# A change to a kernel

A Trainium2 kernel in Tile. Each change is traced through the code before it is run; then its result is given, and at the end why.

## The inputs

From the reference program:

~~~python
D_MODEL = 1024
BATCH = 1
SEQ = 512
DEPTH = 2
SB_HEADS = 4
SB_HEAD_DIM = 128
SB_WIDTH = SB_HEADS * SB_HEAD_DIM
SB_BLOCK = 128
SSM_D_INNER = 3 * D_MODEL // 2
SSM_HEAD_DIM = 64
SSM_HEADS = SSM_D_INNER // SSM_HEAD_DIM
SSM_GROUPS = 8
SSM_STATE = 128
SSM_CONV = 4
SSM_CHUNK = 128
SSM_CONV_DIM = SSM_D_INNER + 2 * SSM_GROUPS * SSM_STATE
FFN_HIDDEN = 2816
NORM_EPS = 1e-6
DT_MIN = 1e-3
DT_MAX = 1e-1
IN_WIDTH = 3 * SB_WIDTH + SSM_D_INNER + SSM_CONV_DIM + SSM_HEADS + 2 * D_MODEL
IN_SPLITS = (
    SB_WIDTH,
    2 * SB_WIDTH,
    3 * SB_WIDTH,
    3 * SB_WIDTH + SSM_D_INNER,
    3 * SB_WIDTH + SSM_D_INNER + SSM_CONV_DIM,
    3 * SB_WIDTH + SSM_D_INNER + SSM_CONV_DIM + SSM_HEADS,
    3 * SB_WIDTH + SSM_D_INNER + SSM_CONV_DIM + SSM_HEADS + D_MODEL,
)
kernel_name = "hybrid_stickbreaking_mamba2_macaron"
_drawn_inputs = setup_inputs
def setup_inputs(seed: int = 0) -> dict:
    key = jax.random.key(seed)
    ks = jax.random.split(key, 24)
    def dense(k, shape, fan_in):
        return jax.random.normal(k, shape, jnp.float32) * (fan_in ** -0.5)
    def gain(k, width):
        return 1.0 + 0.02 * jax.random.normal(k, (DEPTH, width), jnp.float32)
    dt = jnp.exp(jax.random.uniform(ks[8], (DEPTH, SSM_HEADS), jnp.float32,
                                    minval=math.log(DT_MIN), maxval=math.log(DT_MAX)))
    dt_bias = dt + jnp.log(-jnp.expm1(-dt))
    a_log = jnp.log(jax.random.uniform(ks[9], (DEPTH, SSM_HEADS), jnp.float32, minval=1.0, maxval=16.0))
    return {
        "x": jax.random.normal(ks[0], (BATCH, SEQ, D_MODEL), jnp.float32),
        "ffn1_norm": gain(ks[1], D_MODEL),
        "ffn1_w_up": dense(ks[2], (DEPTH, D_MODEL, 2 * FFN_HIDDEN), D_MODEL),
        "ffn1_w_down": dense(ks[3], (DEPTH, FFN_HIDDEN, D_MODEL), FFN_HIDDEN),
        "mix_norm": gain(ks[4], D_MODEL),
        "w_in": dense(ks[5], (DEPTH, D_MODEL, IN_WIDTH), D_MODEL),
        "conv_w": dense(ks[6], (DEPTH, SSM_CONV, SSM_CONV_DIM), SSM_CONV),
        "conv_b": 0.02 * jax.random.normal(ks[7], (DEPTH, SSM_CONV_DIM), jnp.float32),
        "dt_bias": dt_bias,
        "a_log": a_log,
        "d_skip": 1.0 + 0.02 * jax.random.normal(ks[10], (DEPTH, SSM_HEADS), jnp.float32),
        "ssm_norm": gain(ks[11], SSM_D_INNER),
        "w_branch_sb": dense(ks[12], (DEPTH, SB_WIDTH, D_MODEL), SB_WIDTH),
        "w_branch_ssm": dense(ks[13], (DEPTH, SSM_D_INNER, D_MODEL), SSM_D_INNER),
        "w_out": dense(ks[14], (DEPTH, D_MODEL, D_MODEL), D_MODEL),
        "ffn2_norm": gain(ks[15], D_MODEL),
        "ffn2_w_up": dense(ks[16], (DEPTH, D_MODEL, 2 * FFN_HIDDEN), D_MODEL),
        "ffn2_w_down": dense(ks[17], (DEPTH, FFN_HIDDEN, D_MODEL), FFN_HIDDEN),
        "final_norm": 1.0 + 0.02 * jax.random.normal(ks[18], (D_MODEL,), jnp.float32),
    }
def setup_inputs(seed=0):
    import zlib
    import numpy as np
    out = dict(_drawn_inputs(seed))
    spreads = {}
    factors = {'ffn1_norm': 4.034,
     'conv_b': 2.958,
     'd_skip': 7.104,
     'ssm_norm': 4.299,
     'ffn2_norm': 5.583,
     'final_norm': 2.906}
    for name, (base, spread) in spreads.items():
        noise = np.random.default_rng([zlib.crc32(name.encode()), seed]).standard_normal(out[name].shape)
        drawn = base * np.exp(spread * noise) if base else spread * noise
        out[name] = __import__('jax').numpy.asarray(drawn.astype(out[name].dtype))
    for name, factor in factors.items():
        out[name] = (out[name] * factor).astype(out[name].dtype)
    return out
~~~

## The kernel

This version passes the check below. Parts that the changes do not touch are left out, as marked.

~~~python
# ... lines 1 to 4 stand in the diff
from concourse.masks import make_identity
F32 = mybir.dt.float32
F32R = mybir.dt.float32r
I32 = mybir.dt.int32
AF = mybir.ActivationFunctionType
ALU = mybir.AluOpType
PSUM = bass.MemoryType.PSUM
DRAM = bass.MemoryType.DRAM
ENGINES = {mybir.EngineType.PE, mybir.EngineType.Activation, mybir.EngineType.DVE, mybir.EngineType.Pool}
P = 128
SEQ = 512
NT = SEQ // P
DM = 1024
KB = DM // P
DEPTH = 2
SBH = 4
SBW = SBH * P
DIN = 1536
GROUPS = 8
HPG = 3
HD = 64
GW = HPG * HD
HEADS = GROUPS * HPG
FFN = 2816
# ... lines 29 to 33 left out
KCONV = 4
OFF_Q, OFF_K, OFF_V = 0, SBW, 2 * SBW
OFF_Z = 3 * SBW
OFF_X = OFF_Z + DIN
OFF_B = OFF_X + DIN
OFF_C = OFF_B + GROUPS * P
OFF_DT = OFF_C + GROUPS * P
OFF_GS = OFF_DT + HEADS
OFF_GM = OFF_GS + DM
G_FFN1, G_MIX, G_FFN2, G_FIN = 0, 8, 16, 24
G_SSM = 32
G_DTB = 44
# ... lines 46 to 62 stand in the diff
        a, b = 2 * p * GW, (2 * p + 1) * GW
        rows += list(range(a, a + P)) + list(range(b, b + P))
# ... lines 65 to 73 stand in the diff
    return 6 if (layer, f) == (0, 1) else 2
def unit_order(layer):
    def ffn(f):
        for s, (j0, j1) in enumerate(SLICES):
            for j in range(j0, j1):
                if j < pairs_from(layer, f):
                    yield (layer, f, "gate", j), KB
                    yield (layer, f, "up", j), KB
                elif j % 2 == 0:
                    for part in SEVEN:
                        yield (layer, f, "pair", j, part), KB
            for m in OUT_ORDER:
                yield (layer, f, "down", s, m), j1 - j0
# ... lines 87 to 100 stand in the diff
        yield (layer, "bssm", m, 0), 6
        yield (layer, "bssm", m, 1), 6
        if i + 2 < KB:
            yield (layer, "bsb", MERGE_ORDER[i + 2]), SBH
    for m in OUT_ORDER:
        yield (layer, "out", m), KB
    yield from ffn(2)
def all_units():
    table, off = {}, 0
    for layer in range(DEPTH):
        for key, n in unit_order(layer):
            table[key] = (off, n)
            if "pair" not in key or key[-1] in STORED:
                off += n * P * P
    return table, off
class Builder:
# ... lines 117 to 119 left out
    ROOM = 3
    def __init__(self, ctx, tc, xT, wflat, par, taps, out):
        self.tc, self.nc = tc, tc.nc
        self.ctx = ctx
        self.xT, self.wflat, self.par, self.taps, self.out = xT, wflat, par, taps, out
        self.units, _ = all_units()
        self.keys = list(self.units)
        self.pos = 0
        self.raw, self.loaded = [], []
# ... lines 129 to 131 left out
        self.sums, self.early, self.summed = {}, {}, 0
        for i, key in enumerate(self.keys):
# ... lines 134 to 141 left out
    def t(self, pool, shape, tag, dtype=F32, bufs=None):
        return pool.tile(list(shape), dtype, tag=tag, name=self.name(tag), bufs=bufs)
    def tables(self, logs):
        if logs and not self.logs:
            self.nc.scalar.preload_act_table_set("natural_log_exp_and_others")
        self.logs = logs
    def spawn(self, gen, wait=0):
        self.side.append([gen, wait])
    def tick(self):
        for task in list(self.side):
            task[1] -= 1
            if task[1] <= 0:
                try:
                    task[1] = next(task[0])
                except StopIteration:
                    self.side.remove(task)
# ... lines 158 to 160 left out
    def take(self, tag):
        while not self.room[tag]:
            yield 1
        self.room[tag] -= 1
        return self.t(self.mp, [P, SEQ], tag, bufs=self.ROOM)
    def give(self, *tags):
        for tag in tags:
            self.room[tag] += 1
# ... lines 169 to 171 left out
    def fetch(self, i):
        key = self.keys[i]
        raw = None
        if "pair" not in key or key[-1] in ("11", "12", "22"):
            raw = self.t(self.wraw, [P, KB * P], "wraw")
# ... lines 177 to 180 left out
        for key in self.early.get(i, ()):
            raw = self.t(self.sx, [P, KB * P], key[-1], bufs=2)
            self.nc.sync.dma_start(raw, self.stored(key[:-1] + ("s1",)))
            self.spawn(self.onto(key, raw), 9)
    def onto(self, key, raw):
        src = self.stored(key[:-1] + ("22" if key[-1] == "s1" else "11",))
        self.nc.gpsimd.dma_start(raw, src, accum_op=ALU.add)
        self.sums[key] = raw
        yield 1
    def add(self, key):
        base = key[:-1]
        if key[-1] == "s2":
            r = self.sums[key] = self.t(self.sx, [P, KB * P], "s2", bufs=1)
            a, b = self.sums[base + ("s1",)], self.sums.pop(base + ("11",))
        else:
            r = a = self.sums[base + ("s2",)]
            b = self.sums.pop(base + ("12",))
        self.nc.vector.tensor_tensor(r, a, b, op=ALU.add)
        yield 1
    def convert(self, i):
        nc = self.nc
        key = self.keys[i]
        n = self.units[key][1] * P
        raw, self.raw[i] = self.raw[i], None
        if key[-1] in ("s1", "s3"):
            raw = self.sums[key] if key[-1] == "s1" else self.sums.pop(key)
        elif key[-1] in ("s2", "s4"):
            raw = self.sums[key[:-1] + ("s2",)]
# ... lines 209 to 228 left out
    def unit(self, *key, ahead=True):
        assert self.keys[self.pos] == key, (self.keys[self.pos], key)
        if ahead:
            self.ahead()
        w = self.loaded[self.pos]
        assert w is not None, key
        self.loaded[self.pos] = None
        self.pos += 1
        return w
    def mm3(self, ps, a, b, start, stop, **kw):
        mm = self.nc.tensor.matmul
        mm(ps, a[0], b[0], start=start, stop=False, **kw)
        mm(ps, a[1], b[0], start=False, stop=False, **kw)
        mm(ps, a[0], b[1], start=False, stop=stop, **kw)
    def dense(self, ps, w, rhs, k0, k1, start=True, stop=True, each=None, base=None):
        for k in range(k0, k1):
            ks = slice((k - (k0 if base is None else base)) * P, (k - (k0 if base is None else base) + 1) * P)
# ... lines 246 to 250 left out
        ps = self.t(self.pmm, [P, SEQ], "mm")
        self.dense(ps, self.unit(*key), rhs, 0, self.units[key][1])
        return ps
    def project(self, *key, swap=False, aside=False):
        ps = self.t(self.pa, [P, SEQ], "pa") if aside else self.t(self.pmm, [P, SEQ], "mm")
        w, normed = self.unit(*key), self.normed
        if swap and not normed and self.scaled_blocks >= KB // 2:
            new = []
            each = self.swapped(new)
            for _ in range(len(self.hx)):
                next(each)
            self.dense(ps, w, self.h, 0, KB, each=each)
            self.h, self.normed = new, True
        else:
            self.dense(ps, w, self.h, 0, KB)
        return ps, normed
# ... lines 267 to 282 left out
    def combine(self, k, gain):
# ... lines 284 to 296 left out
        two = []
# ... lines 298 to 306 left out
    def open_norm(self, tiles, gain):
        self.tt, self.normed, self.scaled_blocks = tiles, False, 0
        self.spawn(self.scale_blocks(gain))
    def split(self, parts, src, scale=None):
        hi, lo = parts
        if scale is None:
            self.nc.scalar.copy(hi, src)
        else:
            self.nc.scalar.activation(hi, src, AF.Copy, scale=scale)
        yield 1
        if scale is None:
            self.nc.vector.tensor_tensor(lo, src, hi.bitcast(F32), op=ALU.subtract)
        else:
            self.nc.vector.scalar_tensor_tensor(lo, src, scale, hi.bitcast(F32), op0=ALU.mult, op1=ALU.subtract)
    def pair(self, pool, tags, shape=(P, SEQ)):
        return tuple(self.t(pool, shape, tag, F32R) for tag in tags)
# ... lines 323 to 336 stand in the diff
        nc, n = self.nc, 2 * P
        raws, w = self.raw, []
        self.raw, self.loaded = [None, None], [None, None]
        for _ in raws:
            w.append((self.t(self.wsp, [P, KB * P], "whi", F32R), self.t(self.wsp, [P, KB * P], "wlo", F32R)))
        ps = [self.t(self.pa, [P, SEQ], "pa") for _ in raws]
        for k in range(KB):
            for i, (raw, (hi, lo)) in enumerate(zip(raws, w)):
                if k % 2 == 0:
                    cs = slice(k * P, k * P + n)
                    nc.scalar.copy(hi[:, cs], raw[:, cs])
                    nc.vector.tensor_tensor(lo[:, cs], raw[:, cs], hi[:, cs].bitcast(F32), op=ALU.subtract)
                if i == 0:
                    for _ in self.norm_split(k, gain):
                        pass
            ks, h = slice(k * P, k * P + P), self.h[k]
            for a, b in ((0, 0), (1, 0), (0, 1)):
                for p, parts in zip(ps, w):
                    nc.tensor.matmul(p, parts[a][:, ks], h[b], start=k + a + b == 0, stop=k == KB - 1 and b == 1)
# ... lines 356 to 362 left out
    def consts(self):
# ... lines 364 to 373 left out
        with self.tc.tile_pool(name="cst_tmp", bufs=1, reuse_waits="tile") as tp:
# ... lines 375 to 385 left out
        for _ in range(3):
# ... lines 387 to 395 left out
        nc.scalar.activation(hi, x, AF.Copy, scale=gain[:, m:m + 1])
# ... lines 397 to 399 left out
    def norm_square(self, m):
# ... lines 401 to 405 left out
        sq = self.tt[m] if self.pos <= 8 else self.t(self.nrm, [P, SEQ], "sq")
        nc.scalar.activation(sq, x, AF.Square)
        yield 1
        nc.vector.tensor_tensor(self.acc, self.acc, sq, op=ALU.add)
# ... lines 410 to 412 left out
        ps = self.t(self.ptr, [P, SEQ], "pt")
        nc.tensor.matmul(ps, self.ones, self.acc, start=True, stop=True)
# ... lines 415 to 417 left out
        nc.scalar.activation(y, ps, AF.Ln, scale=1.0 / DM, bias=self.eps)
        nc.scalar.activation(y, y, AF.Exp, scale=-0.5)
        nc.scalar.activation(v, ps, AF.Identity, scale=1.0 / DM, bias=self.eps)
# ... lines 421 to 425 left out
    def scaled(self, r, ps, scale=None):
        nc = self.nc
        while self.rs is None:
            yield 1
        if scale is None:
            nc.vector.tensor_tensor(r, ps, self.rs, op=ALU.mult)
        else:
            nc.vector.scalar_tensor_tensor(r, ps, scale, self.rs, op0=ALU.mult, op1=ALU.mult)
# ... lines 434 to 451 left out
    def pair_of_blocks(self, base, fp, two):
# ... lines 453 to 458 left out
        def product(ps, part, rhs, cols, start):
            hi, lo = self.unit(*base, part)
            for j in range(2):
                for k in range(n):
                    ks = slice((j * n + k) * P, (j * n + k + 1) * P)
# ... lines 464 to 501 left out
        assert None not in self.diff
# ... lines 503 to 538 left out
    def ending(self, base, act, n, fp):
# ... lines 540 to 542 left out
        def block(m, ps, cols):
# ... lines 544 to 546 left out
            sq = self.t(fp, [P, SEQ], "g", bufs=4)[:, :half]
# ... lines 548 to 553 left out
            acc = self.acc[:, cols]
# ... lines 555 to 583 left out
        for h in range(2):
            cols = slice(h * half, (h + 1) * half)
            for i, m in enumerate(blocks):
# ... lines 587 to 591 left out
                for k in range(n):
                    ks = slice(k * P, (k + 1) * P)
# ... lines 594 to 599 left out
        while half not in squares:
# ... lines 601 to 603 left out
    def ffn(self, layer, f, gain, gain_next):
        tc = self.tc
        with tc.tile_pool(name=f"act{layer}{f}", bufs=8, reuse_waits="tile") as ap, \
                tc.tile_pool(name=f"sx{layer}{f}", bufs=2, reuse_waits="tile") as self.sx, \
                tc.tile_pool(name=f"ffn{layer}{f}", bufs=3, reuse_waits="tile") as fp:
            self.gated = {}
            for s, (j0, j1) in enumerate(SLICES):
                act = []
                last = s == len(SLICES) - 1
                for j in range(j0, j1):
                    if j % 2 == 0:
                        two = self.pair(ap, ("act", "act"), (P, 2 * SEQ))
# ... lines 616 to 653 left out
    def dt_stage(self, layer, ps):
        nc, mp = self.nc, self.mp
# ... lines 656 to 665 left out
        nc.scalar.activation(u, u, AF.Exp, scale=-1.0)
# ... lines 667 to 684 left out
        nc.vector.tensor_tensor_scan(cum, restart.rearrange("p c t -> p (c t)"), adt, 0.0,
                                     op0=ALU.mult, op1=ALU.add)
# ... lines 687 to 691 left out
        for c in range(NT):
            cs = slice(c * P, (c + 1) * P)
            nc.scalar.activation(pack[b[3], cs], cum[b[3], cs], AF.Exp, scale=-1.0,
                                 bias=cum[b[3], (c + 1) * P - 1:(c + 1) * P])
        ec = self.t(mp, [32, NT], "ec", bufs=1)
# ... lines 697 to 699 left out
        ec_d = self.t(self.dr, [HEADS, NT], "ec_d")
        nc.sync.dma_start(ec_d, ec[0:HEADS, :])
        self.ecb = self.t(mp, [P, HEADS, NT], "ecb", bufs=1)
        nc.sync.dma_start(self.ecb, ec_d.partition_broadcast(P))
        yield 3
        nc.vector.tensor_tensor(pack[b[3]], pack[b[3]], dt[b[3]], op=ALU.mult)
# ... lines 706 to 712 stand in the diff
    def transposed(self, src, n=NT):
        pt = self.t(self.ptr, [P, SEQ], "pt")
        for c in range(n):
            cs = slice(c * P, (c + 1) * P)
            self.nc.tensor.transpose(pt[:, cs], src[:, cs], self.ident)
# ... lines 718 to 743 stand in the diff
    def attention(self, h, parts):
        nc, mp = self.nc, self.mp
        while self.attention_on or "k" not in parts:
            yield 1
# ... lines 748 to 755 stand in the diff
            js, qs = slice(j * P, (j + 1) * P), slice(j * P, SEQ)
            while not self.scratch_free:
                yield 1
            slot = bufs[j] = self.scratch_free.pop(0)
            e = self.scratch[:, slot, :n]
            pz = pzs[j] = self.t(self.pa, [P, SEQ], "pa")
            self.mm3(pz[:, :n], (k[0][:, js], k[1][:, js]), (q[0][:, qs], q[1][:, qs]), True, True)
            yield 1 if n < 300 else 2
            self.tables(True)
            nc.scalar.activation(e, pz[:, :n], AF.Abs)
            nc.scalar.activation(e, e, AF.Exp, scale=-1.0)
            nc.scalar.activation(e, e, AF.Ln, bias=1.0)
            yield 2 if n < 300 else 3
            nc.vector.scalar_tensor_tensor(e, pz[:, :n], 0.0, e, op0=ALU.max, op1=ALU.add)
# ... lines 770 to 778 stand in the diff
                yield 1
            pz = pzs[j]
            for i in reversed(range(j, NT)):
                lhs = self.ntri if i == j else self.nones
                for part in sps[i]:
                    nc.tensor.matmul(pz[:, (i - j) * P:n], lhs, part, start=False,
                                     stop=(i == j and part is sps[i][1]), skip_group_check=True)
            yield 1 if n < 300 else 2
            w = self.scratch[:, bufs[j], :n]
            nc.scalar.activation(w, pz[:, :n], AF.Exp)
            yield 1
            self.causal(w[:, :P], ALU.is_gt)
            yield 1
            two = self.pair(mp, [("bT", "cT", "btok", "dec")[j]] * 2, (P, n))
            yield from self.split(two, w)
            self.scratch_free.append(bufs[j])
            ws[j] = two
# ... lines 796 to 798 left out
        self.spawn(weights(3))
        self.spawn(weights(2))
        while 3 not in ws:
            yield 1
        self.spawn(scores(1))
        self.spawn(weights(1))
        while 2 not in ws:
            yield 1
        self.spawn(scores(0))
        self.spawn(weights(0))
        while 0 not in sps:
# ... lines 810 to 888 stand in the diff
        decs, xdts, xws, states = {}, {}, {}, {}
        finished = []
        def heads(ap):
            return ap.rearrange("p (h d) -> p h d", d=HD)
        def wide(ap):
            return ap.unsqueeze(2).to_broadcast([P, HPG, HD])
        def col(band, c):
            return tok[:, c, 32 * band + h0:32 * band + h0 + HPG]
        def span(c):
# ... lines 898 to 904 stand in the diff
            xdts[c] = self.t(mp, [P, HPG, HD], "xdt")
            nc.gpsimd.tensor_tensor(xdts[c], x, wide(col(0, c)), op=ALU.mult)
            for i in range(HPG):
                nc.scalar.activation(dec[:, i, :], cumb[:, i, span(c)], AF.Relu, scale=-1.0,
                                     bias=tok[:, c, 32 + h0 + i:33 + h0 + i])
            nc.scalar.activation(dec, dec, AF.Exp, scale=-1.0)
# ... lines 911 to 913 left out
            nc.gpsimd.tensor_tensor(heads(y[:, c, :]), x, wide(par[:, G_D + h0:G_D + h0 + HPG]), op=ALU.mult)
        def inner(c):
            pc = self.t(self.ptr, [P, SEQ], "pt")
            pu = pc[:, P:P + GW]
            nc.tensor.matmul(pc[:, :P], bt[:, span(c)], ct[:, span(c)], start=True, stop=True)
            if c < NT - 1:
                nc.tensor.matmul(pu, btok[:, c, :], xws[c].rearrange("p h d -> p (h d)"), start=True, stop=True)
                new = states[c] = self.t(mp, [P, GW], "state")
                if c:
                    nc.vector.tensor_tensor(heads(new), heads(states[c - 1]), wide(self.ecb[:, h0:h0 + HPG, c]),
# ... lines 924 to 928 left out
            elif c < NT - 1:
                nc.vector.tensor_tensor(states[c], pu, states[c], op=ALU.add)
        def outer(c):
# ... lines 932 to 934 left out
            if c:
                nc.tensor.matmul(py[:, GW:2 * GW], ct[:, span(c)], states[c - 1], start=True, stop=True)
            yield 2
            yc = y[:, c, :]
            nc.vector.tensor_tensor(yc, py[:, :GW], yc, op=ALU.add)
            if c:
                t1 = self.t(mp, [P, GW], "t1")
                nc.vector.tensor_tensor(heads(t1), heads(py[:, GW:2 * GW]), wide(col(2, c)), op=ALU.mult)
                yield 1
# ... lines 944 to 952 stand in the diff
            finished.append(c)
        self.spawn(prepare(0))
        yield 3
        self.spawn(inner(0))
        self.spawn(prepare(1))
        for c in range(NT):
            yield self.PITCH
            if c < NT - 1:
                self.spawn(inner(c + 1))
            self.spawn(outer(c))
            if c + 2 < NT:
                self.spawn(prepare(c + 2), 1)
            elif c + 2 == NT and g < GROUPS - 1:
                yield 1
# ... lines 967 to 979 stand in the diff
        side = slice(HD * (g % 2), HD * (g % 2) + HD)
        nc.vector.tensor_tensor(yn, y[:, :, :P], rstd.unsqueeze(2).to_broadcast([P, NT, P]), op=ALU.mult)
        for c in range(NT):
            nc.scalar.activation(tail[:, c, side], y[:, c, P:], AF.Copy, scale=rstd[:, c:c + 1])
        self.ssd_on = False
        todo = [(yn, 3 * (g // 2) + g % 2)]
        if g % 2:
            todo.append((tail, 3 * (g // 2) + 2))
        for src, blk in todo:
            yield 3
            pt = self.transposed(src.rearrange("p c d -> p (c d)")).rearrange("p c d -> p (c d)")
            if src is yn:
                self.give("raw")
            yield 1
            gain = par[:, G_SSM + blk:G_SSM + blk + 1]
            hi, lo = self.pair(self.yt, ("yt", "yt"))
            nc.scalar.activation(hi, pt, AF.Copy, scale=gain)
            yield 1
            nc.vector.scalar_tensor_tensor(lo, pt, gain, hi.bitcast(F32), op0=ALU.mult, op1=ALU.subtract)
            self.y_ssm[blk] = (hi, lo)
        self.groups_left -= 1
    def sigma(self, ps, r, spill=None):
        yield 1
        self.tables(False)
        self.nc.scalar.activation(r, ps, AF.Tanh, scale=0.5)
# ... lines 1005 to 1010 left out
        while r.name not in self.gated:
            yield 1
        self.nc.vector.scalar_tensor_tensor(r, r, 1.0, ps, op0=ALU.add, op1=ALU.mult)
    def merge(self, ps, gs, gm, mg):
        yield from self.gated_part(ps, gm)
        self.nc.vector.tensor_tensor(gs, gs, gm, op=ALU.add)
        yield 1
        two = self.pair(mg, ("mhi", "mlo"))
# ... lines 1019 to 1022 left out
        self.nc.vector.scalar_tensor_tensor(x, ps, 0.5, x, op0=ALU.mult, op1=ALU.add)
        yield from self.x_final(m, gain)
    def mixer(self, layer):
        nc, tc = self.nc, self.tc
        self.y_sb, self.y_ssm = [], [None] * (DIN // P)
# ... lines 1028 to 1032 left out
        for i in range(4):
            while i == 3 and self.scaled_blocks < KB // 2:
                self.tick()
            first.append(self.project(layer, *order[i], swap=i == 3, aside=i < 2))
        xd, self.xd = self.xd, None
        self.xpool.__exit__(None, None, None)
        with ExitStack() as mix:
            enter = mix.enter_context
            branches = ExitStack()
            self.yo = branches.enter_context(
                tc.tile_pool(name=f"yo{layer}", bufs=SBH, side="right", reuse_waits="tile"))
            self.yt = branches.enter_context(
                tc.tile_pool(name=f"yt{layer}", bufs=24, side="right", reuse_waits="tile"))
            gp = enter(tc.tile_pool(name=f"gates{layer}", bufs=2, reuse_waits="tile"))
            gates, self.gated = {}, {}
            self.gd = self.t(self.dr, [2 * EARLY, P, SEQ], "gd")
            def open_gate(t, m):
                ps, _ = self.project(layer, t, m)
                r = self.t(gp, [P, SEQ], t)
                self.spawn(self.sigma(ps, r, self.gd[2 * m + (t == "gm")] if m < EARLY else None))
                return r
            def branch_sb(m):
                self.spawn(self.gated_part(self.product(self.y_sb, layer, "bsb", m), gates[m][0]))
# ... lines 1056 to 1067 stand in the diff
                    if t == "k":
                        self.spawn(self.attention(h, parts[h]), 8 + h if h < 2 else 0)
                self.conv = self.t(self.mp, [P, NCONV], "conv", bufs=1)
# ... lines 1071 to 1084 stand in the diff
            with tc.tile_pool(name=f"mg{layer}", bufs=KB, reuse_waits="tile") as mg, \
                    tc.tile_pool(name=f"gr{layer}", bufs=2, reuse_waits="tile") as gr:
                self.merged = []
                def refill(i):
                    m = MERGE_ORDER[i]
                    gates[m] = [self.t((gp, gr)[i // 2 % 2], [P, SEQ], t) for t in ("gs", "gm")]
                    for r, src in zip(gates[m], self.gd[2 * m:2 * m + 2]):
                        nc.sync.dma_start(r, src)
                        self.gated[r.name] = True
                def merge(i, ps):
                    yield from self.merge(ps, *gates.pop(MERGE_ORDER[i]), mg)
# ... lines 1096 to 1099 left out
                for i, m in enumerate(MERGE_ORDER):
                    ps = self.t(self.pmm, [P, SEQ], "mm")
                    self.dense(ps, self.unit(layer, "bssm", m, 0), self.y_ssm, 0, 6, stop=False)
                    self.dense(ps, self.unit(layer, "bssm", m, 1), self.y_ssm, 6, 12, start=False)
# ... lines 1104 to 1127 left out
    def build(self):
        nc, tc, enter = self.nc, self.tc, self.ctx.enter_context
        self.cst = enter(tc.tile_pool(name="cst", bufs=1))
        self.nrm = enter(tc.tile_pool(name="nrm", bufs=1))
        self.hp = enter(tc.tile_pool(name="hp", bufs=KB))
        self.wraw = enter(tc.tile_pool(name="wraw", bufs=3))
        self.wsp = enter(tc.tile_pool(name="wsp", bufs=3))
        self.dr = enter(tc.tile_pool(name="dr", bufs=2, space=DRAM))
        self.pmm = enter(tc.tile_pool(name="pmm", bufs=4, space=PSUM))
        self.pa = enter(tc.tile_pool(name="pa", bufs=2, space=PSUM))
        self.ptr = enter(tc.tile_pool(name="ptr", bufs=2, space=PSUM))
# ... lines 1139 to 1146 left out
        for _ in range(8):
# ... lines 1148 to 1152 left out
        for layer in range(DEPTH):
# ... lines 1154 to 1162 left out
def decoder(tc, xT, wflat, par, taps, out):
    with ExitStack() as ctx:
        with tc.manual_schedule(engines=ENGINES):
            Builder(ctx, tc, xT, wflat, par, taps, out).build()
def lay_out(inputs):
    import numpy as np
    a = {k: np.asarray(v) for k, v in inputs.items()}
    table, total = all_units()
    flat = np.empty(total, np.float32)
    rows = ssm_rows()
    for layer in range(DEPTH):
        w_in = a["w_in"][layer]
# ... lines 1175 to 1181 stand in the diff
                if key[-1] not in STORED:
                    continue
                r0, c0 = {"11": (0, 0), "12": (DM // 2, 0), "s1": (0, FFN), "22": (DM // 2, FFN)}[key[-1]]
                c0 += key[3] * P
                w = a[f"ffn{key[1]}_w_up"][layer][r0:r0 + DM // 2]
                blk = np.concatenate([w[:, c0:c0 + P], w[:, c0 + P:c0 + 2 * P]])
            elif kind in ("gate", "up"):
                w = a[f"ffn{key[1]}_w_up"][layer]
                c0 = key[3] * P + (FFN if kind == "up" else 0)
                blk = w[:, c0:c0 + P]
            elif kind == "down":
                j0, j1 = SLICES[key[3]]
# ... lines 1194 to 1204 stand in the diff
            elif kind == "bsb":
                blk = a["w_branch_sb"][layer][:, key[2] * P:(key[2] + 1) * P]
            elif kind == "bssm":
                r0 = key[3] * 6 * P
                blk = w_ssm[r0:r0 + 6 * P, key[2] * P:(key[2] + 1) * P]
            else:
                rows_out = [k * P + r for k in MERGE_ORDER for r in range(P)]
                blk = a["w_out"][layer][rows_out, key[2] * P:(key[2] + 1) * P]
            off, _ = table[key]
            dst = flat[off:off + n * P * P].reshape(P, n, P)
            dst[...] = blk.reshape(n, P, P).transpose(1, 0, 2)
    par = np.zeros((DEPTH, P, NPAR), np.float32)
    taps = np.zeros((DEPTH, P, NCONV), np.float32)
    for layer in range(DEPTH):
        p = par[layer]
        p[:, G_FFN1:G_FFN1 + KB] = a["ffn1_norm"][layer].reshape(KB, P).T
        p[:, G_MIX:G_MIX + KB] = a["mix_norm"][layer].reshape(KB, P).T
        p[:, G_FFN2:G_FFN2 + KB] = a["ffn2_norm"][layer].reshape(KB, P).T
# ... lines 1223 to 1239 stand in the diff
        p[:, G_D:G_D + HEADS] = a["d_skip"][layer]
    xT = np.ascontiguousarray(a["x"][0].T).reshape(KB, P, SEQ)
    return {"xT": xT, "wflat": flat, "par": par, "taps": taps}
def kernel(**inputs):
    import numpy as _np
    import concourse.bacc as _bacc
    import concourse.tile as _tile
    from concourse import mybir as _mybir
    from concourse.bass_utils import run_bass_kernel_spmd as _run
    nc = _bacc.Bacc("TRN2", target_bir_lowering=False, num_devices=1)
    arrays, args = {}, []
    for name, a in lay_out(inputs).items():
        a = _np.ascontiguousarray(a)
        arrays[f"in_{name}_dram"] = a
        args.append(nc.dram_tensor(f"in_{name}_dram", a.shape, _mybir.dt.from_np(a.dtype), kind="ExternalInput").ap())
    out = nc.dram_tensor("out_0_dram", (KB, P, SEQ), _mybir.dt.float32, kind="ExternalOutput").ap()
# ... lines 1256 to 1260 left out
~~~

## The check

Each version is built for the chip and then run in the instruction-level simulator with its race detector on. The run must end, and the outputs must be finite and agree with the reference within bounds. A version can fail by a data race, a semaphore race, a deadlock, NaN or inf, wrong values, a read of memory that it has not written, or a refusal by the build. The simulator fills memory that was never written with NaN and refuses most reads of bytes that still belong to an earlier tile. Tile gives a tile its slot at its first write; tiles of one tag take their slots in the order in which the code first writes them, while other ready work may be reordered; a deadlock over slots is found when the kernel is built.

## Change 1, to the kernel above

~~~diff
--- before.py
+++ after.py
@@ -1,4 +1,5 @@
 from contextlib import ExitStack
+from functools import partial
 import concourse.bass as bass
 import concourse.tile as tile
 from concourse import mybir
@@ -46,17 +47,37 @@
 G_ALOG = G_DTB + 1
 G_D = G_ALOG + 1
 NPAR = G_D + HEADS
-GROUP_ORDER = (3, 4, 0, 1, 2)
 EARLY = 6
-GATE_AT = {1: "gs", 3: "gm"}
 MERGE_ORDER = tuple(range(EARLY, KB)) + tuple(range(EARLY))
 OUT_ORDER = tuple(i // 2 + KB // 2 * (i % 2) for i in range(KB))
-NCONV = GROUPS * 4 * (KCONV + 1)
-def group_cols(g):
-    x0, z0 = OFF_X + g * GW, OFF_Z + g * GW
-    b0, c0 = OFF_B + g * P, OFF_C + g * P
-    return (list(range(x0, x0 + GW)) + list(range(z0, z0 + GW))
-            + list(range(b0, b0 + P)) + list(range(c0, c0 + P)))
+TAPS = KCONV + 1
+NCONV = (DIN // P + 2 * GROUPS) * TAPS
+def group_steps():
+    gates = iter([(t, m) for m in range(EARLY) for t in ("gs", "gm")])
+    for p in range(GROUPS // 2):
+        a, b = 2 * p, 2 * p + 1
+        if p == 0:
+            steps = [("z", p), ("b", a), 1, ("c", a), ("x", 0), 1, ("x", 1), ("x", 2), 1, ("b", b), ("c", b), 1]
+        else:
+            steps = [("b", a), ("c", a), 1, ("x", 3 * p), ("x", 3 * p + 1), ("z", p), ("x", 3 * p + 2), p < 3,
+                     ("b", b), ("c", b), p < 2, p < 2]
+            if p == 3:
+                steps[2] = 0
+        for step in steps:
+            if step in (0, 1):
+                if step:
+                    yield next(gates)
+            else:
+                yield step
+    yield from gates
+    for m in range(EARLY, KB):
+        yield "gs", m
+        yield "gm", m
+def conv_at(kind, i):
+    if kind == "x":
+        return OFF_X + i * P, i * TAPS
+    at = (OFF_B, OFF_C)[kind == "c"] + i * P
+    return at, (DIN // P + GROUPS * (kind == "c") + i) * TAPS
 def ssm_rows():
     rows = []
     for p in range(GROUPS // 2):
@@ -65,9 +86,11 @@
         rows += list(range(a + P, a + GW)) + list(range(b + P, b + GW))
     return rows
 def qkv_order():
-    yield from (("q", 0), ("k", 0), ("q", 1), ("k", 1), ("v", 0), ("v", 1))
+    yield from (("q", 0), ("k", 0), ("q", 1), ("k", 1))
+    for u in range(NT):
+        yield "v", u
     for h in range(2, SBH):
-        yield from (("q", h), ("k", h), ("v", h))
+        yield from (("q", h), ("k", h))
         if h == SBH - 2:
             yield "dt", None
 def pairs_from(layer, f):
@@ -87,14 +110,12 @@
     yield from ffn(1)
     for t, h in qkv_order():
         yield ((layer, "dt") if t == "dt" else (layer, t, h)), KB
-    for g in range(GROUPS):
-        for i, c in enumerate(GROUP_ORDER):
-            yield (layer, "grp", g, c), KB
-            if g < EARLY and i in GATE_AT:
-                yield (layer, GATE_AT[i], g), KB
-    for m in range(EARLY, KB):
-        yield (layer, "gs", m), KB
-        yield (layer, "gm", m), KB
+    for kind, i in group_steps():
+        if kind == "z":
+            for u in range(NT):
+                yield (layer, "z", i, u), 2 * 2 * GW // P
+        else:
+            yield (layer, kind, i), KB
     for m in MERGE_ORDER[:2]:
         yield (layer, "bsb", m), SBH
     for i, m in enumerate(MERGE_ORDER):
@@ -323,14 +344,14 @@
     def opening_loads(self):
         nc, n = self.nc, 2 * P
         self.raw = [self.t(self.wraw, [P, KB * P], "wraw") for _ in range(2)]
-        def weights(queue, i, cs):
+        def weights(i, cs):
             off, _ = self.units[self.keys[i]]
             src = self.wflat[off:off + KB * P * P].rearrange("(p f) -> p f", p=P)
-            queue.dma_start(self.raw[i][:, cs], src[:, cs])
+            nc.sync.dma_start(self.raw[i][:, cs], src[:, cs])
         nc.scalar.dma_start(self.pars[0], self.par[0])
         for m in range(0, KB, 2):
             for i in range(2):
-                weights(nc.sync if m else nc.scalar, i, slice(m * P, m * P + n))
+                weights(i, slice(m * P, m * P + n))
                 nc.sync.dma_start(self.x[m + i], self.xT[m + i])
         nc.scalar.dma_start(self.pars[1], self.par[1])
     def opening(self, gain):
@@ -706,7 +727,7 @@
         yield 3
         pt = self.transposed(pack)
         yield 1
-        self.tok = self.t(mp, [P, NT, P], "tok", bufs=1)
+        self.tok = self.t(self.nrm, [P, NT, P], "sq")
         nc.vector.tensor_copy(self.tok, pt)
         self.give("raw", "raw", "cv", "cv")
         self.dt_done = True
@@ -718,26 +739,38 @@
         return pt[:, :n * P].rearrange("p (c d) -> p c d", d=P)
     def qkv_parts(self, t, ps, normed, parts):
         scale = P ** -0.5 if t == "q" else None
-        if normed and t != "v":
+        if normed:
             two = self.pair(self.yt, ("yt", "yt"))
             yield from self.split(two, ps, scale)
             parts[t] = two
             return
         r = yield from self.take("raw")
-        if normed:
-            self.nc.scalar.copy(r, ps)
-        else:
-            yield from self.scaled(r, ps, scale)
-        yield 4 if t == "v" else 2
-        if t == "v":
-            r = self.transposed(r)
-            yield 2
-            two = self.pair(self.yt, ("yt", "yt"), (P, NT, P))
-        else:
-            two = self.pair(self.yt, ("yt", "yt"))
+        yield from self.scaled(r, ps, scale)
+        yield 2
+        two = self.pair(self.yt, ("yt", "yt"))
         yield from self.split(two, r)
         self.give("raw")
         parts[t] = two
+    def by_tokens(self, done, n, *key):
+        assert self.normed
+        ps = []
+        for u in range(NT):
+            w = self.unit(*key, u)
+            for c in range(NT):
+                if u == 0:
+                    ps.append(self.t(self.pmm, [P, SEQ], "mm")[:, :n])
+                for k in range(2):
+                    ks, cs = slice(k * n, (k + 1) * n), slice(c * P, (c + 1) * P)
+                    self.mm3(ps[c], [t[:, cs] for t in self.h[2 * u + k]], [t[:, ks] for t in w],
+                             u + k == 0, u == NT - 1 and k == 1)
+                    if n == SEQ or c % 2 == 0 or k == 0:
+                        self.tick()
+                if u == NT - 1:
+                    self.spawn(done(c, ps[c]))
+    def v_part(self, c, ps):
+        two = self.pair(self.yt, ("yt", "yt"))
+        yield from self.split(two, ps)
+        self.v[c] = two
     def causal(self, ap, op):
         self.nc.gpsimd.affine_select(out=ap, in_=ap, pattern=[[1, P]], compare_op=op, fill=0.0,
                                      base=0, channel_multiplier=-1)
@@ -748,8 +781,11 @@
         self.attention_on = True
         yield 1
         q, k = parts["q"], parts["k"]
-        at = [sum(SEQ - i * P for i in range(j)) for j in range(NT + 1)]
-        spt = [self.t(mp, [P, at[NT]], "xz", F32R) for _ in range(2)]
+        long, rest, short = [], [], self.t(mp, [P, 2, P], "xs", F32R, bufs=3)
+        for _ in range(2):
+            long.append(self.t(mp, [P, SEQ + 2 * P], "xs", F32R, bufs=3))
+            rest.append(self.t(mp, [P, SEQ - P], "z", F32R, bufs=NT))
+        spt = [[long[i][:, :SEQ], rest[i], long[i][:, SEQ:], short[:, i, :]] for i in range(2)]
         pzs, sps, ws, bufs, ready = {}, {}, {}, {}, set()
         def scores(j):
             n = SEQ - j * P
@@ -770,9 +806,9 @@
             yield 1
             self.causal(e[:, :P], ALU.is_gt)
             yield 1
-            yield from self.split([s[:, at[j]:at[j] + n] for s in spt], e)
+            yield from self.split([s[j] for s in spt], e)
             yield 2 if n < 300 else 3
-            sps[j] = [s[:, at[j]:at[j] + n] for s in spt]
+            sps[j] = [s[j] for s in spt]
         def weights(j):
             n = SEQ - j * P
             while j not in sps:
@@ -810,79 +846,101 @@
             yield 1
         yield 1
         self.attention_on = False
-        while len(ws) < NT or "v" not in parts:
+        while len(ws) < NT or len(self.v) < NT:
             yield 1
         yield 2
-        v = parts["v"]
         po = self.t(self.ptr, [P, SEQ], "pt")
         for j in range(NT):
-            self.mm3(po[:, j * P:], (v[0][:, j, :], v[1][:, j, :]), ws[j], j == 0, j == NT - 1,
+            self.mm3(po[:, j * P:], [t[:, h * P:(h + 1) * P] for t in self.v[j]], ws[j], j == 0, j == NT - 1,
                      skip_group_check=True)
         yield 2
         two = self.pair(self.yo, ("ohi", "olo"))
         yield from self.split(two, po)
         self.y_sb.append(two)
-    def conv_block(self, g, c, ps, proj):
+    def opened(self):
+        while len(self.y_sb) < SBH or not self.dt_done:
+            yield 1
+        self.tables(False)
+    def conv_block(self, kind, i, ps):
         nc, mp = self.nc, self.mp
         r = yield from self.take("raw")
         u = yield from self.take("cv")
-        early = len(self.y_sb) < SBH or not self.dt_done
-        src, scale = u, 1.0
-        if c == 2:
-            if early:
-                nc.vector.tensor_copy(u, ps)
-            else:
-                src = ps
-            scale = 0.5
-            yield 1
-        else:
-            k0 = (g * 4 + (0, 1, None, 2, 3)[c]) * (KCONV + 1)
-            tap = [self.conv[:, k0 + i:k0 + i + 1] for i in range(KCONV + 1)]
-            nc.scalar.activation(u, ps, AF.Identity, scale=tap[KCONV - 1], bias=tap[KCONV])
-            yield 2
-            for i in range(1, KCONV):
-                nc.vector.scalar_tensor_tensor(u[:, i:], ps[:, :SEQ - i], tap[KCONV - 1 - i], u[:, i:],
-                                               op0=ALU.mult, op1=ALU.add)
-                yield 1
-            yield 1
-        while len(self.y_sb) < SBH or not self.dt_done:
-            yield 1
-        self.tables(False)
-        nc.scalar.activation(r, src, AF.Tanh, scale=scale)
+        _, k0 = conv_at(kind, i)
+        tap = [self.conv[:, k0 + j:k0 + j + 1] for j in range(TAPS)]
+        nc.scalar.activation(u, ps, AF.Identity, scale=tap[KCONV - 1], bias=tap[KCONV])
+        yield 2
+        for j in range(1, KCONV):
+            nc.vector.scalar_tensor_tensor(u[:, j:], ps[:, :SEQ - j], tap[KCONV - 1 - j], u[:, j:],
+                                           op0=ALU.mult, op1=ALU.add)
+            yield 1
+        yield 1
+        yield from self.opened()
+        nc.scalar.activation(r, u, AF.Tanh)
         yield 1
         if self.cumb is None:
             self.load_cum(0)
-        if "xz" not in proj:
-            proj["xz"] = self.t(mp, [P, NT, 2 * GW], "xz")
-            proj["bT"] = self.t(mp, [P, SEQ], "bT")
-            proj["cT"] = self.t(mp, [P, SEQ], "cT")
-            proj["btok"] = self.t(mp, [P, NT - 1, P], "btok")
-        dst = proj["bT"] if c == 3 else proj["cT"] if c == 4 else u
-        nc.vector.scalar_tensor_tensor(dst, r, 1.0, src, op0=ALU.add, op1=ALU.mult)
+        dst = u
+        if kind != "x":
+            dst = self.ssm[i][kind] = self.t(mp, [P, SEQ], kind + "T")
+        nc.vector.scalar_tensor_tensor(dst, r, 1.0, u, op0=ALU.add, op1=ALU.mult)
         yield 2
-        if c < 3:
+        if kind == "x":
+            p, i = divmod(i, 3)
             pt = self.transposed(dst)
             yield 1
-            nc.scalar.activation(proj["xz"][:, :, c * P:(c + 1) * P], pt, AF.Copy, scale=0.5 if c == 2 else 1.0)
-            yield 1
-        elif c == 3:
+            for g in (2 * p, 2 * p + 1):
+                a, b = max(i * P, g % 2 * GW), min((i + 1) * P, (g % 2 + 1) * GW)
+                if a < b:
+                    if "x" not in self.ssm[g]:
+                        while not self.room["xs"]:
+                            yield 1
+                        self.room["xs"] -= 1
+                        self.ssm[g]["x"] = self.t(mp, [P, NT, GW], "xs", bufs=3)
+                    nc.scalar.activation(self.ssm[g]["x"][:, :, a - g % 2 * GW:b - g % 2 * GW],
+                                         pt[:, :, a - i * P:b - i * P], AF.Copy, scale=0.5)
+                    self.ssm[g]["x", i] = True
+            yield 1
+        elif kind == "b":
             pt = self.transposed(dst, NT - 1)
             yield 1
-            nc.scalar.copy(proj["btok"], pt)
+            tok = self.t(mp, [P, NT - 1, P], "btok")
+            nc.scalar.copy(tok, pt)
+            self.ssm[i]["btok"] = tok
         self.give("raw", "cv")
-        proj["done"].add(c)
+    def z_part(self, p, c, ps):
+        nc = self.nc
+        while not self.room["z"]:
+            yield 1
+        self.room["z"] -= 1
+        z = self.t(self.mp, [P, 2 * GW], "z", bufs=NT)
+        if len(self.y_sb) < SBH or not self.dt_done:
+            nc.scalar.copy(z, ps)
+            yield from self.opened()
+            r = yield from self.take("raw")
+            nc.scalar.activation(r[:, :2 * GW], z, AF.Tanh, scale=0.5)
+            yield 1
+            nc.vector.scalar_tensor_tensor(z, r[:, :2 * GW], 1.0, z, op0=ALU.add, op1=ALU.mult)
+            self.give("raw")
+        else:
+            self.tables(False)
+            nc.scalar.activation(z, ps, AF.Tanh, scale=0.5)
+            yield 1
+            nc.vector.scalar_tensor_tensor(z, z, 1.0, ps, op0=ALU.add, op1=ALU.mult)
+        for g in (2 * p, 2 * p + 1):
+            self.ssm[g]["z", c] = z[:, g % 2 * GW:(g % 2 + 1) * GW]
     def load_cum(self, g):
         self.cumb = self.t(self.mp, [P, HPG, SEQ], "cumb", bufs=1)
         self.nc.sync.dma_start(self.cumb, self.cum_d[g * HPG:(g + 1) * HPG, :].partition_broadcast(P))
-    def ssd_group(self, layer, g, proj):
+    def ssd_group(self, layer, g):
         nc, mp, tok = self.nc, self.mp, None
         par = self.pars[layer]
         h0 = g * HPG
-        while self.ssd_on or not {0, 1, 3, 4} <= proj["done"]:
+        proj = self.ssm[g]
+        while self.ssd_on or not {"c", "btok", ("x", g % 2), ("x", 1 + g % 2)} <= set(proj):
             yield 1
         tok = self.tok
         self.ssd_on = True
-        xz, bt, ct, btok = (proj[k] for k in ("xz", "bT", "cT", "btok"))
+        xs, bt, ct, btok = (proj[k] for k in ("x", "b", "c", "btok"))
         cumb = self.cumb
         y = self.t(mp, [P, NT, GW], "y", bufs=1)
         ss = self.t(mp, [P, NT], "ss")
@@ -898,7 +956,7 @@
             return slice(c * P, (c + 1) * P)
         def prepare(c):
             dec = decs[c] = self.t(mp, [P, HPG, P], "dec")
-            x = heads(xz[:, c, :GW])
+            x = heads(xs[:, c, :])
             if c < NT - 1:
                 xws[c] = self.t(mp, [P, HPG, HD], "xw")
                 nc.gpsimd.tensor_tensor(xws[c], x, wide(col(3, c)), op=ALU.mult)
@@ -944,9 +1002,11 @@
                 nc.gpsimd.tensor_tensor(yc, yc, t1, op=ALU.add)
             else:
                 yield 1
-            while 2 not in proj["done"]:
+            while ("z", c) not in proj:
                 yield 1
-            nc.gpsimd.tensor_tensor(yc, yc, xz[:, c, GW:], op=ALU.mult)
+            nc.gpsimd.tensor_tensor(yc, yc, proj["z", c], op=ALU.mult)
+            if g % 2:
+                self.give("z")
             yield 2
             sq = self.t(mp, [P, GW], "t1")
             nc.scalar.activation(sq, yc, AF.Square, accum_out=ss[:, c:c + 1])
@@ -967,13 +1027,14 @@
                 self.load_cum(g + 1)
         while len(finished) < NT:
             yield 1
+        self.give("xs")
         yield 1
         nc.vector.tensor_scalar(ss, ss, 1.0 / GW, EPS, op0=ALU.mult, op1=ALU.add)
         rstd = self.t(mp, [P, NT], "gny")
         self.rsqrt_small(ss, rstd)
         yield 2
         if g % 2 == 0:
-            self.tail = self.t(mp, [P, NT, P], "tail", bufs=1)
+            self.tail = self.t(self.nrm, [P, NT, P], "acc")
         tail = self.tail
         yn = yield from self.take("raw")
         yn = yn.rearrange("p (c d) -> p c d", d=P)
@@ -1056,12 +1117,17 @@
             with tc.tile_pool(name=f"mp{layer}", bufs=2, reuse_waits="tile") as self.mp:
                 self.attention_on, self.ssd_on, self.dt_done = False, False, False
                 self.groups_left, self.cumb = GROUPS, None
-                self.room = {"raw": self.ROOM, "cv": self.ROOM}
+                self.room = {"raw": self.ROOM, "cv": self.ROOM, "xs": 3, "z": NT}
+                self.v, self.ssm = {}, [{} for _ in range(GROUPS)]
                 self.scratch, self.scratch_free = self.t(self.mp, [P, HPG, SEQ], "cumb", bufs=1), list(range(HPG))
                 parts = [{} for _ in range(SBH)]
                 for i, (t, h) in enumerate(order):
                     if t == "dt":
                         self.spawn(self.dt_stage(layer, self.project(layer, "dt")[0]))
+                        continue
+                    if t == "v":
+                        if h == 0:
+                            self.by_tokens(self.v_part, SEQ, layer, "v")
                         continue
                     ps, normed = first[i] if i < len(first) else self.project(layer, t, h)
                     self.spawn(self.qkv_parts(t, ps, normed, parts[h]))
@@ -1071,14 +1137,14 @@
                 nc.sync.dma_start(self.conv, self.taps[layer])
                 nc.vector.tensor_scalar(self.conv, self.conv, 0.5, None, op0=ALU.mult)
                 for g in range(GROUPS):
-                    proj = {"done": set()}
-                    for i, c in enumerate(GROUP_ORDER):
-                        self.spawn(self.conv_block(g, c, self.project(layer, "grp", g, c)[0], proj))
-                        if g < EARLY and i in GATE_AT:
-                            open_gate(GATE_AT[i], g)
-                    self.spawn(self.ssd_group(layer, g, proj))
-                for m in range(EARLY, KB):
-                    gates[m] = [open_gate(t, m) for t in ("gs", "gm")]
+                    self.spawn(self.ssd_group(layer, g))
+                for kind, i in group_steps():
+                    if kind == "z":
+                        self.by_tokens(partial(self.z_part, i), 2 * GW, layer, "z", i)
+                    elif kind in ("gs", "gm"):
+                        gates.setdefault(i, []).append(open_gate(kind, i))
+                    else:
+                        self.spawn(self.conv_block(kind, i, self.project(layer, kind, i)[0]))
                 for m in MERGE_ORDER[:2]:
                     branch_sb(m)
                 self.flush()
@@ -1175,7 +1241,6 @@
         w_ssm = a["w_branch_ssm"][layer][rows]
         dt_w = np.zeros((DM, 4, 32), np.float32)
         dt_w[:, :, :HEADS] = w_in[:, None, OFF_DT:OFF_DT + HEADS]
-        grp = [w_in[:, group_cols(g)] for g in range(GROUPS)]
         for key, n in unit_order(layer):
             kind = key[1] if key[1] not in (1, 2) else key[2]
             if kind == "pair":
@@ -1194,11 +1259,17 @@
                 blk = a[f"ffn{key[1]}_w_down"][layer][j0 * P:j1 * P, key[4] * P:(key[4] + 1) * P]
             elif kind == "dt":
                 blk = dt_w.reshape(DM, P)
-            elif kind in ("q", "k", "v"):
-                c0 = {"q": OFF_Q, "k": OFF_K, "v": OFF_V}[kind] + key[2] * P
+            elif kind in ("q", "k"):
+                c0 = {"q": OFF_Q, "k": OFF_K}[kind] + key[2] * P
                 blk = w_in[:, c0:c0 + P]
-            elif kind == "grp":
-                blk = grp[key[2]][:, key[3] * P:(key[3] + 1) * P]
+            elif kind in ("v", "z"):
+                c0, width = (OFF_V, SBW) if kind == "v" else (OFF_Z + key[2] * 2 * GW, 2 * GW)
+                blk = np.concatenate([w_in[r0:r0 + P, c0 + c:c0 + c + P]
+                                      for r0 in range(2 * key[-1] * P, 2 * (key[-1] + 1) * P, P)
+                                      for c in range(0, width, P)])
+            elif kind in ("x", "b", "c"):
+                c0, _ = conv_at(kind, key[2])
+                blk = w_in[:, c0:c0 + P]
             elif kind in ("gs", "gm"):
                 c0 = (OFF_GS if kind == "gs" else OFF_GM) + key[2] * P
                 blk = w_in[:, c0:c0 + P]
@@ -1223,17 +1294,11 @@
         p[:, G_FIN:G_FIN + KB] = a["final_norm"].reshape(KB, P).T
         p[:, G_SSM:G_SSM + DIN // P] = a["ssm_norm"][layer][rows].reshape(DIN // P, P).T
         cw, cb = a["conv_w"][layer], a["conv_b"][layer]
-        for g in range(GROUPS):
-            cols = group_cols(g)
-            for i, c in enumerate((0, 1, 3, 4)):
-                k0 = (g * 4 + i) * (KCONV + 1)
-                for r in range(P):
-                    col = cols[c * P + r] - OFF_X
-                    if col >= 0:
-                        taps[layer, r, k0:k0 + KCONV] = cw[:, col]
-                        taps[layer, r, k0 + KCONV] = cb[col]
-                    else:
-                        taps[layer, r, k0 + KCONV - 1] = 1.0
+        for kind, n in (("x", DIN // P), ("b", GROUPS), ("c", GROUPS)):
+            for i in range(n):
+                c0, k0 = conv_at(kind, i)
+                taps[layer, :, k0:k0 + KCONV] = cw[:, c0 - OFF_X:c0 - OFF_X + P].T
+                taps[layer, :, k0 + KCONV] = cb[c0 - OFF_X:c0 - OFF_X + P]
         for b in range(4):
             p[32 * b:32 * b + HEADS, G_DTB] = a["dt_bias"][layer]
             p[32 * b:32 * b + HEADS, G_ALOG] = a["a_log"][layer]
~~~

### Trace

1. The diff, in order:
   - `partial` is imported.
   - `group_cols` and `GROUP_ORDER` become `group_steps` and `conv_at`. NCONV goes from 160 to 28*5 = 140.
   - `qkv_order` yields q0 k0 q1 k1, then v in four row slices, then q2 k2 dt q3 k3.
   - `unit_order` gets z in four slices of 6 blocks.
   - The opening weight loads all move to the sync queue.
   - `tok` moves to nrm tag "sq" and `tail` to nrm tag "acc".
   - `by_tokens` holds four "mm" banks, and `v_part` fills `self.v`.
   - Attention keeps its split scores in "xs" (bufs 3) and "z" (bufs NT = 4).
   - `conv_block` is rewritten. `z_part` uses tag "z". `ssd_group` reads `self.ssm[g]`. Rooms "xs" and "z" are added.
   - `lay_out` and the taps follow the new order.

2. `group_steps`: do the gates come to 12? p=0 has four 1s. p=1 has 1, True, True, True = 4. p=2 has 1, True, False, False = 2. p=3 has none. That makes 10, and `yield from gates` gives the last two. `gates.setdefault(i, []).append` puts gs before gm, and the same generator drives `unit_order` and the mixer, so the assert in `unit` holds.

3. Weight layout. For z, r0 covers two row blocks and c is 0, 128, 256, so 6 blocks, and `ks = k*384:(k+1)*384` picks row block 2u+k. For v there are 8 blocks with ks 512 wide. The left operand is `self.h[2*u+k][:, cs]`, giving [tokens, columns]. `start` holds only at u+k=0 and `stop` at u=3, k=1. Each ps tile has its own bank, so no group clears another's bits.

4. Scaling. The taps are halved on the chip, so u is conv/2 and `(tanh(u)+1)*u` is silu(conv). x is copied with 0.5, while z is `(tanh(z/2)+1)*z` = 2 silu(z). The group output is linear in x, the skip term included, so 0.5*2 = 1. b and c are unscaled, as they should be. The values agree.

5. x columns. Block i of pair p covers pair columns 128i..128i+127. For i=1 and g even: a=128, b=192. For g odd: a=192, b=256, destination 0:64, source 64:128. Even groups wait for ("x",0),("x",1) and odd groups for ("x",1),("x",2). Every column is written before `ssd_group` starts.

6. Space in mp, bytes per partition. Gone: xz 2*6144, tok 2048, tail 2048 = 16384. New: xs 3*3072 = 9216 and z 4*1536 = 6144, together 15360. It shrinks.

7. PSUM at v. q1 and k1 hold two of the four "mm" banks. All four q/k tasks run at tick 1 if `self.rs` is set. q0, k0 and q1 take the three "raw" rooms. q0 gives its room back at tick 4 and k1 reads its bank in that same tick, before c=2 and c=3 write. This closes for the printed lines.

8. yt. q/k take 16 tiles and v takes 8, which is 24 slots. The y_ssm tiles come after `opened`, when attention has been emitted. This closes.

9. Split scores. The widths 512, 384, 256, 128 match `long[:SEQ]`, `rest`, `long[SEQ:]` and `short`. `part is sps[i][1]` still compares the same objects. A head writes three xs tiles and two z tiles. The next head's xs writes wait for the previous head's matmuls in `weights(0)`, which need only operands that are already split.

10. Tag "z" has two users: the `rest` tiles (two per head) and the `z_part` tiles. Only the second counts in `self.room["z"]`, which starts at 4. Question: can four z tiles be written before head 3 first writes its `rest`? In `z_part` the early branch does `nc.scalar.copy(z, ps)` before `yield from self.opened()`, and `opened` waits for `len(self.y_sb) == SBH`. So four such tiles can hold all four slots while attention is unfinished.

11. Ticks from the first attention spawn. v by tokens gives 4*4*2 = 32. q2, k2, dt, q3, k3 come through `dense`, whose tick line is left out. `by_tokens` ticks once per full-width mm3, and the same rate in `dense` gives 8 a unit, so 40. z then begins near tick 72 and has 6 ticks per u. Its slice u=3 starts near 90, and the four `z_part` tasks first run near 93, 94, 96 and 97.

12. Ticks of one head starting at T:
    - scores(3): product at T+2, activations T+3, vector T+5, causal T+6, split T+7 and T+8, `sps[3]` at T+10.
    - weights(3): `ws[3]` near T+14.
    - scores(1): spawned near T+15, product T+16, activations T+18, vector T+21, causal T+22, first write of `rest` T+23.
    - scores(0): spawned near T+17, `sps[0]` near T+29, `attention_on` False near T+31.

    Heads are serial through `while self.attention_on`. Head 0 starts at 8, head 1 at 39, head 2 at 70, head 3 at 101. Head 3's `rest` is first written near 124.

13. The two together. At 93 head 2's `rest` takes two slots and z c=0, c=1 the other two. z c=2 and c=3 wait for head 2's `rest`, which is freed by matmuls of weights(1) and weights(0). Their last split on ScalarE is emitted near 95, before z c=2 at 96, so those two get slots. Now all four slots hold z tiles, and near 124 head 3's split for j=1 asks for one.

14. Who frees a z tile? Its last reader is the multiply in `outer(c)` of the odd group. That group needs conv blocks past `opened`, and those need `y_sb` of length 4. Head 3 appends to `y_sb` only after `ws[0]` and `ws[1]`, whose products read the blocked `rest`. The circle closes: head 3 waits on a z slot, and the z tiles wait on head 3.

15. Would another place fail earlier? `tok` in "sq" and `tail` in "acc" need the norm's own tiles dead. The lines that allocate the next `acc` are left out. `give("z")` by odd groups only is right, since both groups of a pair share the tile.

16. Forecast: arithmetic, layout and space hold. The weak place is tag "z", shared between uncounted attention tiles and z tiles written early. On the tick count the cycle forms on every schedule and the build would report a deadlock over slots. The doubt is the hidden tick rate of `dense`.

Verdict before the run: it deadlocks (chance of passing: 36 in 100).

### Result

The version deadlocked.

~~~text
DeadlockException: Deadlock detected!
Tile cumb_747_4778 (needed by I-4779, InstDMACopy from kernel.py::933) is waiting for a slot of tag 'cumb' of pool 'mp0' (bufs=1); all of that tag's slots are held by cumb_537_3630.
Tile wraw_730_4700 (needed by I-4701, InstDMACopy from kernel.py::198) is waiting for a slot of tag 'wraw' of pool 'wraw' (bufs=3); all of that tag's slots are held by wraw_705_4525, wraw_718_4589, wraw_724_4641.
Tile z_694_4466 (needed by I-4646, InstTensorCopy from kernel.py::334) is waiting for a slot of tag 'z' of pool 'mp0' (bufs=4); all of that tag's slots are held by z_684_4409, z_685_4417, z_686_4439, z_689_4451.
If the tiles on a line above must be live at the same time, raise bufs= for their tag or give some of them another tag.
  line 1321, in kernel: with _tile.TileContext(nc) as tc:
~~~

## Trying a fix

Steps 10, 13 and 14 name this cycle. z_694_4466 waits at line 334, the copy in `split`, for a "z" slot as an attention `rest` tile. The holders z_684_4409, z_685_4417, z_686_4439 and z_689_4451 fit the four early `z_part` tiles. The cumb and wraw lines likely follow from it.

~~~diff
--- before.py
+++ after.py
@@ -782,9 +782,9 @@
         yield 1
         q, k = parts["q"], parts["k"]
-        long, rest, short = [], [], self.t(mp, [P, 2, P], "xs", F32R, bufs=3)
+        long, short = [], self.t(mp, [P, 2, P], "xs", F32R, bufs=3)
+        rest = self.t(mp, [P, 2, SEQ - P], "y", F32R, bufs=1)
         for _ in range(2):
             long.append(self.t(mp, [P, SEQ + 2 * P], "xs", F32R, bufs=3))
-            rest.append(self.t(mp, [P, SEQ - P], "z", F32R, bufs=NT))
-        spt = [[long[i][:, :SEQ], rest[i], long[i][:, SEQ:], short[:, i, :]] for i in range(2)]
+        spt = [[long[i][:, :SEQ], rest[:, i, :], long[i][:, SEQ:], short[:, i, :]] for i in range(2)]
         pzs, sps, ws, bufs, ready = {}, {}, {}, {}, set()
         def scores(j):
~~~

Tag "z" then serves `z_part` alone, as its room counts. Both `rest` halves take 2 * 384 * 4 = 3072 bytes, exactly the "y" slot, which `ssd_group` writes only after `opened`, so space does not grow. One slot now serializes heads, but `rest` is written later than the equally reused xs tiles. The remaining risk is a hidden second fault: later `z_part` tasks hold "mm" banks while waiting for room. Chance of passing: 70 in 100.

The patched version deadlocked.

~~~text
DeadlockException: Deadlock detected!
Tile y_591_3907 (needed by I-4096, InstTensorCopy from kernel.py::334) is waiting for a slot of tag 'y' of pool 'mp0' (bufs=1); all of that tag's slots are held by y_624_4071.
Tile wraw_652_4221 (needed by I-4222, InstDMACopy from kernel.py::198) is waiting for a slot of tag 'wraw' of pool 'wraw' (bufs=3); all of that tag's slots are held by wraw_610_3999, wraw_622_4061, wraw_632_4122.
If the tiles on a line above must be live at the same time, raise bufs= for their tag or give some of them another tag.
  line 1321, in kernel: with _tile.TileContext(nc) as tc:
~~~

### A second try, on top of the first

The first cause stands, by the first message. The patch fell short, because "y" was not free. y_591_3907 waits at line 334, I-4096, where `split` first writes a head's `rest`. The holder y_624_4071 was created later yet written earlier. Heads are serial and `ssd_group` waits for conv blocks past `opened`, so neither printed user of "y" fits; the holder is likely a tile of a left-out line, perhaps in `dt_stage`, whose last use is ordered behind I-4096. wraw_652_4221 likely only follows. Split scores need storage that only counted users share. The short xs tile uses 256 of 768 columns, so one 384-column `rest` fits there. The other can keep one "z" slot reserved from `z_part` until all heads have appended to `y_sb`; heads reuse it serially.

~~~diff
--- before.py
+++ after.py
@@ -782,9 +782,9 @@
         yield 1
         q, k = parts["q"], parts["k"]
-        long, short = [], self.t(mp, [P, 2, P], "xs", F32R, bufs=3)
-        rest = self.t(mp, [P, 2, SEQ - P], "y", F32R, bufs=1)
+        long, short = [], self.t(mp, [P, SEQ + P], "xs", F32R, bufs=3)
         for _ in range(2):
             long.append(self.t(mp, [P, SEQ + 2 * P], "xs", F32R, bufs=3))
-        spt = [[long[i][:, :SEQ], rest[:, i, :], long[i][:, SEQ:], short[:, i, :]] for i in range(2)]
+        rest = [short[:, 2 * P:], self.t(mp, [P, SEQ - P], "z", F32R, bufs=NT)]
+        spt = [[long[i][:, :SEQ], rest[i], long[i][:, SEQ:], short[:, i * P:(i + 1) * P]] for i in range(2)]
         pzs, sps, ws, bufs, ready = {}, {}, {}, {}, set()
         def scores(j):
@@ -858,4 +858,6 @@
         yield from self.split(two, po)
         self.y_sb.append(two)
+        if len(self.y_sb) == SBH:
+            self.give("z")
     def opened(self):
         while len(self.y_sb) < SBH or not self.dt_done:
@@ -1118,5 +1120,5 @@
                 self.attention_on, self.ssd_on, self.dt_done = False, False, False
                 self.groups_left, self.cumb = GROUPS, None
-                self.room = {"raw": self.ROOM, "cv": self.ROOM, "xs": 3, "z": NT}
+                self.room = {"raw": self.ROOM, "cv": self.ROOM, "xs": 3, "z": NT - 1}
                 self.v, self.ssm = {}, [{} for _ in range(GROUPS)]
                 self.scratch, self.scratch_free = self.t(self.mp, [P, HPG, SEQ], "cumb", bufs=1), list(range(HPG))
~~~

Three early `z_part` tiles and one head tile fill the four "z" slots; the fourth `z_part` waits for the room given with the last `y_sb`. The short tile takes 640 columns of a 768-column slot, so space does not grow. The new risk is that the waiting `z_part` keeps one of four "mm" banks until head 3 ends, leaving three for about five units. Later pairs waiting for room with banks held could still hide a fault. Chance of passing: 72 in 100.

The patched version passed the check.

The run confirms that the reserved "z" slot and the packed `short` tile pass the check; the patched version was not run on a chip. The patch cures the cycle. It gives up the early copy of one `z_part` tile, whose "mm" bank stays held meanwhile. The heads need not share a single "z" slot from the start, since the other three are kept from them only once early `z_part` tiles are written. Nor must every sharer be counted, as the second try put it: the heads' tiles under "z" stay uncounted, and the lower count leaves them a slot. The owner of y_624_4071 stays a guess at left-out lines, and no run tested the packing and the reservation apart.

## Why change 1 failed

The deciding rule comes from the message and the code: tiles of one tag share its `bufs` slots, so a hand-kept room must count an uncounted user, or leave it a slot, wherever the counted tiles can be written before that user is done and their release waits on that user. Before the change, `conv_block` wrote its "xz" tile only after its wait for `y_sb`, so attention never met it. The first try moved the tiles to a tag that another tile already held: printed users alone do not show that a tag is free.

On a chip. The build stops while the instructions are being ordered, so no program exists and nothing reaches a chip.

The trace in hindsight. The forecast was right. Step 10 decided it: the tag has two users and only one is counted. Steps 11 to 14 placed the four z tiles before the last head's `rest` and closed the circle, and the order of the tile numbers agrees with them.

Steps 11 to 13 rested on the assumed tick rate of `dense`, whose line is left out, and step 7 on `self.rs` being set. The result bears out the z order, not each tick number. Step 15's doubt about "acc" concerns lines that the patched version keeps, and the check passed with them.

To carry over. When a change puts tiles of two users under one tag and guards it with a hand-kept count, check that the count covers both users or leaves the uncounted one its slots, and whether tiles written early can fill every slot while the work that must precede their release still needs one.
